# A change to a kernel

A Trainium2 kernel in raw Bass. Each change is traced through the code before it is run; then its result is given, and at the end why.

## The inputs

From the reference program:

~~~python
D_MODEL = 1024
BATCH = 1
SEQ = 256
DEPTH = 2
N_A = DEPTH // 2
N_B = DEPTH - N_A
HEAD_DIM = 64
CHUNK = 128
N_SG = 12
SG_WIDTH = N_SG * HEAD_DIM
DIL_PAIRS = ((128, 1), (512, 4), (2048, 16))
HEADS_PER_DIL = 4
N_DIL_HEADS = HEADS_PER_DIL * len(DIL_PAIRS)
DIL_Q_WIDTH = N_DIL_HEADS * HEAD_DIM
DIL_OUT_WIDTH = HEADS_PER_DIL * HEAD_DIM
N_MEM = 256
MEM_HEADS = 4
MEM_WIDTH = MEM_HEADS * HEAD_DIM
N_EXPERTS = 16
N_EXPERT_GROUPS = 4
EXPERTS_PER_GROUP = N_EXPERTS // N_EXPERT_GROUPS
TOP_K = 2
D_EXPERT = 1024
MOE_BLOCK = 128
ALPHA = (2 * DEPTH) ** 0.25
BETA = (8 * DEPTH) ** -0.25
LN_EPS = 1e-5
ATT_SCALE = 1.0 / math.sqrt(HEAD_DIM)
RET_HEADS = 8
RET_DK = 64
RET_DV = 128
RET_CHUNK = 128
RET_THETA = 10000.0
DSA_HEADS = 8
DSA_DIM = 64
ROT_DIM = DSA_DIM // 4
ROPE_THETA = 500000.0
IDX_HEADS = 4
IDX_DIM = 64
TOPK_MAX = 256
Q_BLOCK = 128
RWKV_HEADS = 8
RWKV_DIM = 64
DECAY_LORA = 64
AAA_LORA = 64
GATE_LORA = 128
RWKV_GN_EPS = 64e-5
D_FF = 2816
RMS_EPS = 1e-6
def setup_inputs(seed=0):
    out = dict(first_inputs(seed))
    for name, value in second_inputs(seed + 1).items():
        if name != "x":
            out[name + "_2"] = value
    return out
def setup_inputs(seed=0):
    import zlib
    import numpy as np
    out = dict(_drawn_inputs(seed))
    spreads = {}
    factors = {'sg_ln_g': 7.659,
     'sg_ln_b': 3.231,
     'norm_ffa_2': 2.7,
     'rwkv_w2_2': 8.0,
     'rwkv_a0_2': 2.848,
     'rwkv_k_k_2': 26.378,
     'rwkv_k_a_2': 5.21,
     'rwkv_ln_w_2': 16.819,
     'rwkv_ln_b_2': 23.986,
     'norm_ffb_2': 4.198,
     'norm_final_2': 22.842}
    for name, (base, spread) in spreads.items():
        noise = np.random.default_rng([zlib.crc32(name.encode()), seed]).standard_normal(out[name].shape)
        drawn = base * np.exp(spread * noise) if base else spread * noise
        out[name] = __import__('jax').numpy.asarray(drawn.astype(out[name].dtype))
    for name, factor in factors.items():
        out[name] = (out[name] * factor).astype(out[name].dtype)
    return out
~~~

## The kernel

This version passes the check below. Parts that the changes do not touch are left out, as marked.

~~~python
from contextlib import ExitStack
import math
import numpy as np
import concourse.bass as bass
from concourse import mybir
F32 = mybir.dt.float32
F32R = mybir.dt.float32r
I32 = mybir.dt.int32
ALU = mybir.AluOpType
ACT = mybir.ActivationFunctionType
AX = mybir.AxisListType
P = 128
D = 1024
KC = D // P
SEQ = 256
T = SEQ // P
LAYERS = 2
# ... lines 18 to 35 left out
ALPHA = (2 * LAYERS) ** 0.25
# ... lines 37 to 45 left out
BANKS = 4
BLK = 256
# ... lines 48 to 76 left out
def constants():
# ... lines 78 to 115 left out
    for name, rot, theta in (("ret", HD, 10000.0), ("rot", ROT, 500000.0)):
        inv = (f(theta) ** (-np.arange(0, rot, 2, dtype=f) / f(rot))).astype(f)
        ang = (np.arange(SEQ, dtype=f)[:, None] * inv[None, :]).astype(f)
        for fn, g in (("cos", np.cos), ("sin", np.sin)):
            v = g(ang.astype(np.float64)).astype(f).reshape(T, P, rot // 2).transpose(1, 0, 2)
            two[f"{name}_{fn}"] = v.reshape(P, -1)
    out = []
    for part in (one, two):
        at, n, cols = {}, 0, []
        for name, v in part.items():
            at[name] = (n, n + v.shape[1])
            n += v.shape[1]
            cols.append(np.ascontiguousarray(v, f))
        out.append((at, np.ascontiguousarray(np.concatenate(cols, 1))))
# ... lines 130 to 144 left out
    def take(self):
        place, turn = self.n % self.size, self.n // self.size
        self.n += 1
        return place, turn
# ... lines 149 to 151 left out
def build(nc, a, out, regions=("A", "moe0", "B", "moe1", "two"), layers_two=LAYERS):
    (c1_at, _), (c2_at, _) = constants()
    NC = max(max(v[1] for v in c1_at.values()), max(v[1] for v in c2_at.values()))
    with ExitStack() as ctx:
# ... lines 156 to 165 left out
        X = sb("x_tok", [P, T, D])
# ... lines 167 to 172 left out
        ps = ctx.enter_context(nc.psum_tensor("psum", [P, 8, 512], F32))
# ... lines 174 to 206 left out
        SEMS = {r: stage_semaphores("_" + r, slots) for r, slots in RING_OF.items()}
        s_full, s_free, s_slot, s_acc_full, s_acc_free, s_used, s_v2p, s_a2p, s_v2a, s_a2v = SEMS["A"]
# ... lines 209 to 227 left out
        class Engine:
# ... lines 229 to 298 left out
            def skip(self, k=1):
                self.pieces.n += k
            def take(self):
                return self.pieces.take()[0]
            def filled(self):
                return self.pieces.value((self.pieces.n - 1) // BANKS + 1)
            def emptied(self):
                return self.pieces.value((self.pieces.n - 1) // BANKS + 1)
            def read_out(self, n):
                return self.pieces.value(n // BANKS + 2)
        class Tensor(Engine):
            def pad(self):
                while self.pieces.n % BANKS:
                    b = self.take()
                    self.e.wait_ge(s_free[b], self.emptied())
# ... lines 314 to 318 left out
            def transposes(self, blocks):
                b = self.take()
                self.e.wait_ge(s_free[b], self.emptied())
                for lo, src, rows, cols in blocks:
                    last = nc.tensor.transpose(ps[0:cols, b, lo:lo + rows], src, ident[0:rows, 0:rows])
# ... lines 324 to 329 left out
            def gemm_tok(self, act, kc=KC, n=BLK, col=0, width=None, slot=None, first_inc=None):
                if slot is None:
# ... lines 332 to 334 left out
                self.e.wait_ge(s_free[b], self.emptied())
                width = width or n
                w = ring[:, slot, :kc * width].rearrange("p (k n) -> p k n", n=width)
                for t in range(T):
                    for k in range(kc):
                        last = self.mm(ps[:, b, t * BLK:t * BLK + n], act[:, k, t * P:(t + 1) * P],
                                       w[:, k, col:col + n], start=(k == 0), stop=(k == kc - 1))
# ... lines 342 to 345 left out
            def gemm_chan(self, act, ready=None):
# ... lines 347 to 349 left out
                self.e.wait_ge(s_free[b], self.emptied())
# ... lines 351 to 358 left out
        class Stream(Engine):
# ... lines 360 to 374 left out
            def load(self, src, n, width):
                s, r = self.jobs.take()
                self.wait_slot(() if self.before is None else (EXPERT_SLOTS - SLOTS + s,))
# ... lines 378 to 386 left out
            def empty(self, jobs):
                for _ in range(jobs):
# ... lines 389 to 393 left out
        class Relay(Engine):
            def freed(self, jobs=1, pieces=1):
                for _ in range(pieces):
                    b, r = self.pieces.take()
                self.e.wait_ge(s_full[b], self.pieces.value(r + 1))
                self.jobs.n += jobs
                self.e.sem_inc(s_used, jobs)
# ... lines 401 to 412 left out
            def sync(self):
                self.e.drain()
# ... lines 415 to 443 left out
        CAT, CAT_H = view(lay.at, KC, SEQ), lay(KC, SEQ, of=W_parts)
        CAT_L, X_L, MEM_H, MEM_L = (view(lo, KC, SEQ, of=W_parts) for lo in (3584, 5632, 0, 7680))
# ... lines 446 to 457 left out
        LSUM, MX, NMX, RCP = (tiny(DIL_HEADS, T) for _ in range(4))
        ST, MVAR, RSTD = tiny(T, 12, 6)[:, :, 0:4, :], tiny(T, 2), tiny(T)
# ... lines 460 to 468 left out
        LG, PR, SEL, E01, GATES, POS, PSEL = (tiny(T, EXPERTS) for _ in range(7))
# ... lines 470 to 478 left out
        B_X_L, B_CAT_L = view(0, KC, SEQ, of=W_parts), view(11776, 4, SEQ, of=W_parts)
# ... lines 480 to 488 left out
        def rows_of(h):
            return slice((h % 2) * HD, (h % 2) * HD + HD)
# ... lines 491 to 495 left out
        def copy_channels(en, mine, dst, n_chunks, gain=None, bias=None):
            for i, c in enumerate(range(0, n_chunks, 2)):
                if i % 2 != mine:
                    en.skip()
                    continue
# ... lines 501 to 503 left out
                for j in range(m):
                    src, o = ps[:, b, j * SEQ:(j + 1) * SEQ], dst[:, c + j, :]
                    if gain is not None:
# ... lines 507 to 517 left out
        def pe_turn_tokens(src=H, ready=None):
            entry = pe.pieces.n
            banks = [pe.take() for _ in range(KC // 2)]
# ... lines 521 to 532 left out
        def chunk_ready(entry, k):
            if k % 2 == 0:
                pe.e.wait_ge(s_free[(entry + k // 2) % BANKS], pe.read_out(entry + k // 2))
        def pe_scores(heads, q, k, first_inc=None):
            for h in heads:
                b = pe.take()
                pe.e.wait_ge(s_free[b], pe.emptied())
# ... lines 540 to 545 left out
        def v_scores(heads, probs, bias=None):
            for h in heads:
                b = v.take()
                v.e.wait_ge(s_full[b], v.filled())
                if bias is None:
                    nc.vector.tensor_reduce(MX[:, h, :], heads2(b), AX.X, ALU.max)
                    v.sync()
                    nc.vector.tensor_scalar(NMX[:, h, :], MX[:, h, :], -SCALE, None, ALU.mult).then_inc(s_v2a, 1)
                    continue
# ... lines 555 to 560 left out
                nc.vector.tensor_reduce(MX[:, h, :], BUF["scores"][:, i], AX.X, ALU.max)
                v.sync()
                nc.vector.tensor_scalar(NMX[:, h, :], MX[:, h, :], -1.0, None, ALU.mult).then_inc(s_v2a, 1)
            if bias is not None:
                v.e.wait_ge(s_a2v, v.c["a2v"].next(2))
            else:
                for n in range(v.pieces.n - len(heads), v.pieces.n):
                    v.e.wait_ge(s_free[(n) % BANKS], v.read_out(n))
# ... lines 569 to 594 left out
        def pe_values(heads, probs, val, out_head, first, final, bank0=4):
# ... lines 596 to 601 left out
            def values(h, i, n):
                pe.e.wait_ge(s_free[(n) % BANKS], pe.read_out(n))
# ... lines 604 to 626 left out
        def v_norm(buf, n, eps, gain=None, bias=None):
            sub = n // 256 if n % 512 else n // 512
            w = n // sub
            for t in range(T):
                for i in range(sub):
                    nc.vector.bn_stats(ST[:, t, i, :], buf[:, t, i * w:(i + 1) * w])
            v.sync()
            for t in range(T):
                nc.vector.bn_aggr(MVAR[:, t, :], ST[:, t, 0:sub, :])
# ... lines 636 to 645 left out
        def s_root(x=None):
            s.e.wait_ge(s_v2a, s.c["v2a"].next())
            x = RSTD[:, :] if x is None else x
            nc.scalar.activation(x, x, ACT.Sqrt).then_inc(s_a2v, 1)
        def v_root_of(t):
            nc.vector.bn_aggr(MVAR[:, t, :], ST[:, t, :, :]).then_inc(s_v2a, 1)
# ... lines 652 to 654 left out
                nc.scalar.activation(RSTD[:, t:t + 1], MVAR[:, t, 1:2], ACT.Sqrt, bias=LNEPS[:, :]).then_inc(s_a2v, 1)
        def s_root_table():
            nc.scalar.activation(READY[:, :], EPS[:, :], ACT.Sqrt)
        def v_rstd(t):
# ... lines 659 to 666 stand in the diff
        def v_gain_and_bias(loads):
            v.e.wait_ge(s_load["gb"], 16 * loads)
            v.sync()
            for t in range(T):
                nc.vector.tensor_tensor(X[:, t, :], X[:, t, :], GB[:, 0, :], ALU.mult)
            v.sync()
            for t in range(T):
                nc.vector.tensor_tensor(X[:, t, :], X[:, t, :], GB[:, 1, :], ALU.add)
        def s_load_gb(gain, bias, n):
            s.e.wait_ge(s_v2a, s.c["v2a"].next())
            for j, x in enumerate((gain, bias) if bias is not None else (gain,)):
# ... lines 678 to 689 left out
        def copy_piece(en, dst):
            b = en.take()
            en.e.wait_ge(s_full[b], en.filled())
            if en is s:
                nc.scalar.activation(dst, heads2(b), ACT.Copy).then_inc(s_free[b], 1)
            else:
                nc.vector.tensor_copy(dst, heads2(b)).then_inc(s_free[b], 1)
        def v_take_acc(dst):
# ... lines 698 to 704 stand in the diff
                v.e.wait_ge(s_full[b], v.filled())
                x = X[:, :, i * BLK:(i + 1) * BLK]
                nc.vector.scalar_tensor_tensor(x, x, ALPHA, heads2(b), ALU.mult, ALU.add).then_inc(s_free[b], 1)
# ... lines 708 to 720 stand in the diff
                v.sync()
                nc.vector.bn_aggr(MVAR[:, t, :], ST[:, t, 0:2, :]).then_inc(s_v2a, 1)
        def v_residual(n_pieces, factor=ALPHA, first=0):
            for i in range(first, first + n_pieces):
                b = v.take()
                v.e.wait_ge(s_full[b], v.filled())
                x = X[:, :, i * BLK:(i + 1) * BLK]
                nc.vector.scalar_tensor_tensor(x, x, factor, heads2(b), ALU.mult, ALU.add).then_inc(s_free[b], 1)
        def pe_a():
# ... lines 730 to 736 left out
            pe.to_channels(X, KC)
# ... lines 738 to 748 left out
            pe.e.wait_ge(s_free[(q_piece) % BANKS], pe.read_out(q_piece))
            pe_scores(MH, mem_q, mem_k(0))
            pe.e.wait_ge(s_v2p, pe.c["v2p"].next())
            for i in range(3):
                b = pe.take()
                pe.e.wait_ge(s_free[b], pe.emptied())
# ... lines 755 to 760 left out
            pe_values(MH, PRB, mem_v(0), lambda h: h, True, True)
            pe.e.wait_ge(s_v2p, pe.c["v2p"].next())
            pe.to_channels(UG, 6)
# ... lines 764 to 772 stand in the diff
            s.e.dma_start(X[:, :, :], a["x"].rearrange("(t p) n -> p t n", p=P)).then_inc(s_load["x"], 16)
            s_part_high()
            s_high(MEM_H, None)
            s_part_high()
# ... lines 777 to 796 left out
            copy_piece(s, MV[1])
            s_part_high()
            s_values(MH)
            s_load_gb(a["ln1_g"][0], a["ln1_b"][0], D)
# ... lines 801 to 807 stand in the diff
            v_low(MEM_L, MEM_H, None)
            v_part_low()
            v_part_low()
            v.skip()
            v_low(X_L, XH, None)
            for _ in range(8):
# ... lines 814 to 854 left out
            nc.vector.tensor_copy(CAT_H[:, 6:8, :], mem_out)
            v.sync()
            nc.vector.tensor_tensor(CAT_L[:, 6:8, :], mem_out, f32(CAT_H[:, 6:8, :]), ALU.subtract).then_inc(s_acc_free, 1)
            v_low(CAT_L, CAT_H, None, 6)
            v_residual_and_stats(lambda i: i < 2 and v_part_low())
        def g_a():
            g.skip(4)
            g.freed()
            g.skip(4)
            for _ in range(1 + 7):
                g.freed()
            g.skip(4)
            g.freed()
# ... lines 868 to 875 stand in the diff
            sp.blocks(a["w_mem_v"][0], 0, MEM_W)
            sp.blocks(a["w_in_a"], 0, (RAW - 2) * BLK)
            sp.e.dma_start(C[:, P:a["tables1"].shape[1]], a["tables1"][:, P:]).then_inc(s_load["tables1"], 16)
            sp.e.dma_start(SGW[:, :, :], a["sg_w"].rearrange("g p q -> p g q")).then_inc(s_load["sgw"], 16)
# ... lines 880 to 891 left out
        def pe_b():
            pe.stage("B")
            pe_params()
            entry = pe_turn_tokens(X)
            x = (XH, B_X_L)
            pe_chan(x, entry)
            for _ in range(4):
                pe_chan(x)
            q_piece = pe.pieces.n - 2
            pe.e.wait_ge(s_free[q_piece % BANKS], pe.read_out(q_piece))
            pe_scores(MH, mem_q, mem_k(1))
            for _ in range(2):
                pe_chan(x)
            for n in range(2):
                pe.e.wait_ge(s_free[(pe.pieces.n - 1 - n) % BANKS], pe.read_out(pe.pieces.n - 1 - n))
# ... lines 907 to 913 left out
            def values(h, n):
                pe.e.wait_ge(s_free[n % BANKS], pe.read_out(n))
# ... lines 916 to 925 left out
            for h in range(DIL_HEADS):
                n = turned(h)
                if h:
                    if (h - 1) % DIL_OUT == 0:
                        done = v_pieces[(h - 1) // DIL_OUT]
                        pe.e.wait_ge(s_free[done % BANKS], pe.read_out(done))
# ... lines 932 to 941 left out
            for d in range(3):
                b = pe.take()
                pe.e.wait_ge(s_free[b], pe.emptied())
# ... lines 945 to 951 left out
                last.then_inc(s_full[b], 1)
            pe_values(MH[2:], PRB, mem_v(1), lambda h: h, False, True, 7)
            pe.e.wait_ge(s_acc_free, pe.c["accf"].value(pe.c["accf"].n + 2))
# ... lines 955 to 960 stand in the diff
                        for k in range(4):
                            last = products(ps[:, b, t * BLK:(t + 1) * BLK],
# ... lines 963 to 968 stand in the diff
            s_root_table()
            s_stds()
            s_part_high()
            gain, bias = norm_col("ln2_g", 0), norm_col("ln2_b", 0)
            for i in (1, 0, 3, 2):
                y = B_Y[i]
                if i % 2:
                    s.skip(2)
                    b, full = (s.pieces.n - 1) % BANKS, s.filled()
                    s.e.wait_ge(s_full[b], full)
# ... lines 979 to 1031 left out
            s_values(MH[:2])
            for d in range(3):
                b = s.take()
                s.e.wait_ge(s_full[b], s.filled())
# ... lines 1036 to 1047 stand in the diff
            for i in range(KC // 2):
                banks.append(v.take())
                if i % 2 == 0:
                    v.e.wait_ge(s_full[banks[i]], v.filled())
# ... lines 1052 to 1082 left out
            def softmax_head(h):
# ... lines 1084 to 1090 left out
                nc.vector.tensor_reduce(MX[:, h, :], SBUFF[:, h % 2], AX.X, ALU.max)
# ... lines 1092 to 1133 left out
            for d in range(3):
                b = v.take()
                v.e.wait_ge(s_free[b], v.read_out(v.pieces.n - 1))
# ... lines 1137 to 1142 left out
            nc.vector.tensor_copy(flat(CAT_H[:, 0:2, :]), DIL_RATES[:, 0, :])
            v.sync()
            nc.vector.tensor_tensor(flat(B_CAT_L[:, 0:2, :]), DIL_RATES[:, 0, :], flat(f32(CAT_H[:, 0:2, :])),
# ... lines 1146 to 1148 left out
            nc.vector.tensor_copy(flat(CAT_H[:, 2:4, :]), ps[:, 7, :])
            v.sync()
            nc.vector.tensor_tensor(flat(B_CAT_L[:, 2:4, :]), ps[:, 7, :], flat(f32(CAT_H[:, 2:4, :])),
                                    ALU.subtract).then_inc(s_acc_free, 1)
            v_residual_and_stats()
        def g_b():
            g.stage("B")
            g.skip(5)
            for _ in range(5):
                g.freed()
            g.skip(4)
            for _ in range(2):
                g.freed()
            g.skip(3)
            g.freed()
            for h in range(DIL_HEADS):
                g.skip(2 if h + 3 < DIL_HEADS else 1)
# ... lines 1166 to 1173 stand in the diff
            sp.blocks(a["w_k_shared"], 0, SG)
            sp.blocks(a["w_v_shared"], 0, SG)
            for c in (0, 512):
                sp.load(a["w_out_b"][:, c:c + 512], 4, 512)
# ... lines 1178 to 1186 left out
        def pe_moe(l):
            pe.stage(f"moe{l}")
            entry = pe_turn_tokens(X)
# ... lines 1190 to 1192 left out
            pe.e.wait_ge(s_free[b], pe.emptied())
# ... lines 1194 to 1207 left out
            pe.e.wait_ge(s_free[b], pe.emptied())
# ... lines 1209 to 1216 left out
            def two_pieces():
                opened = [pe.take() for _ in range(2)]
                for b in opened:
                    pe.e.wait_ge(s_free[b], pe.emptied())
                return opened
            def step(j, opened, act, first=None):
                rows = []
                for e in range(2):
                    if first is None:
# ... lines 1226 to 1242 left out
            def gather(i):
                b = pe.take()
                pe.e.wait_ge(s_free[b], pe.emptied())
                for kk in range(4):
                    for t in range(T):
                        last = pe.mm(ps[:, b, kk * P:(kk + 1) * P], pair_rows(X[:, t, :], i * 4 + kk), PM[:, t, :],
                                     start=(t == 0), stop=(t == T - 1))
                last.then_inc(s_full[b], 1)
                return pe.pieces.n - 1
# ... lines 1252 to 1266 stand in the diff
            def down(last):
                up_piece = pe.pieces.n - 2
                pe.e.wait_ge(s_v2p, pe.c["v2p"].next())
                gathered = [] if last else [gather(0)]
                turned = []
                for i in range(2):
                    read(up_piece + i)
                    pe.transposes([(jj * P, pair_rows(HG, i * 4 + jj), P, P) for jj in range(4)])
                    turned.append(pe.pieces.n - 1)
                if not last:
                    gathered.append(gather(1))
                for t in range(T):
                    pe.transposes([(0, PG[:, t, :], P, P)])
                for piece in turned:
                    read(piece)
# ... lines 1282 to 1285 left out
                gate = None if last else begin(gathered)
                for t in range(T):
                    read(down_piece - 2 + t)
# ... lines 1289 to 1291 left out
                if last:
                    for half in range(2):
                        read(down_piece + half)
# ... lines 1295 to 1297 left out
                else:
                    for half in range(2):
                        read(down_piece + half)
                        for t in range(T):
                            scatter(t, half)
                return gate
            pe.e.wait_ge(s_v2p, pe.c["v2p"].next())
            rest(begin([gather(0), gather(1)]), 0)
            loops(pe, l, later_pairs(pe), lambda i: rest(down(False)))
# ... lines 1307 to 1336 left out
            evict(flat(XG[:, 0:4, :]))
            s.skip()
            loops(s, l, later_pairs(s), lambda i: pair(False))
            pair(True)
# ... lines 1341 to 1348 stand in the diff
            v_gain_and_bias(4 + 4 * l)
            b = v.take()
            v.e.wait_ge(s_full[b], v.filled())
            logits = ps[:, b, 0:T * EXPERTS].rearrange("p (t n) -> p t n", t=T)
            nc.vector.tensor_reduce(MX[:, 0, :], logits, AX.X, ALU.max)
# ... lines 1354 to 1361 left out
            nc.vector.tensor_reduce(LSUM[:, 0, :], PR[:, :, :], AX.X, ALU.add)
# ... lines 1363 to 1411 left out
            nc.vector.tensor_reduce(LSUM[:, 0, :], GATES[:, :, :], AX.X, ALU.add)
# ... lines 1413 to 1421 left out
            nc.vector.tensor_reduce(CNT[:, 0:1], ps[:, b, 32:48], AX.X, ALU.max).then_inc(s_free[b], 1)
# ... lines 1423 to 1426 left out
            def places(pr):
                cols = bass.ds(pr * 2, 2)
                nc.vector.tensor_copy(POS2[:, :, :], PSEL[:, :, cols])
                nc.vector.tensor_copy(GT2[:, :, :], GATES[:, :, cols])
                v.sync()
                nc.vector.tensor_scalar(PSEL[:, :, cols], POS2[:, :, :], -float(CAP), None, ALU.add)
# ... lines 1433 to 1447 left out
            def pair(i, last):
# ... lines 1449 to 1456 left out
                for half in range(2):
                    b = v.take()
                    v.e.wait_ge(s_full[b], v.filled())
                    gate = v.pieces.n - 3
                    v.e.wait_ge(s_free[gate % BANKS], v.read_out(gate))
# ... lines 1462 to 1473 left out
            nc.vector.tensor_reduce(CNT[:, 4:5], CNT[:, 1:SEQ // CAP], AX.X, ALU.add)
# ... lines 1475 to 1480 left out
        def g_moe(l):
            g.stage(f"moe{l}")
            g.skip(6 + 2)
            def steps_done(n):
                for _ in range(n):
# ... lines 1486 to 1488 left out
            def down(last):
                g.skip(4 if last else 6)
                steps_done(3)
                g.freed(2, 2)
            def gate_and_up():
                steps_done(6)
                g.freed(2, 2)
                g.freed(2, 2)
# ... lines 1497 to 1596 left out
        def v_rms(between=None):
            for t in range(T):
# ... lines 1599 to 1601 left out
                nc.vector.tensor_scalar(H[:, t, :], X[:, t, :], RSTD[:, t:t + 1], None, ALU.mult).then_inc(s_v2p, 1)
                if t == 0 and between is not None:
                    between()
        def s_rate(t):
            s.e.wait_ge(s_x, s.c["x"].next())
            nc.scalar.activation(H[:, t, :], X[:, t, :], ACT.Square, accum_out=SS[:, t:t + 1])
# ... lines 1608 to 1622 left out
        def v_part_low(in_h=False):
            sl = v.job()
            buf, _ = v.high(in_h)
            v.e.wait_ge(s_hi, v.c["hi"].next())
            nc.vector.tensor_tensor(ring_parts[:, sl, :], ring[:, sl, :], f32(HIGH[buf]), ALU.subtract).then_inc(s_split, 1)
        def pe_parts(n, in_h=False):
            pe.e.wait_ge(s_split, pe.c["split"].next())
            sl = pe.job()
            buf, _ = pe.high(in_h)
            return [x.rearrange("p (k n) -> p k n", n=n) for x in (HIGH[buf], ring_parts[:, sl, :])]
# ... lines 1633 to 1641 left out
        def products(out, lhs, rhs, start, stop):
            pe.mm(out, lhs[0], rhs[0], start=start, stop=False)
            pe.mm(out, lhs[0], rhs[1], start=False, stop=False)
            return pe.mm(out, lhs[1], rhs[0], start=False, stop=stop)
        def pe_tok(act, entry=None, first_inc=None):
            w = pe_parts(BLK)
            b = pe.take()
            pe.e.wait_ge(s_free[b], pe.emptied())
            for t in range(T):
                for k in range(KC):
                    if entry is not None and t == 0:
                        chunk_ready(entry, k)
                    last = products(ps[:, b, t * BLK:(t + 1) * BLK], [x[:, k, t * P:(t + 1) * P] for x in act],
                                    [x[:, k, :] for x in w], k == 0, k == KC - 1)
# ... lines 1656 to 1661 stand in the diff
            pe.e.wait_ge(s_free[b], pe.emptied())
            for j in range(2):
                for k in range(KC):
                    if entry is not None and j == 0:
                        chunk_ready(entry, k)
                    last = products(ps[:, b, j * SEQ:(j + 1) * SEQ], [x[:, k, j * P:(j + 1) * P] for x in w],
                                    [x[:, k, :] for x in act], k == 0, k == KC - 1)
            last.then_inc(s_full[b], 1)
        def s_high(dst, gain, n_chunks=KC):
            for c in range(0, n_chunks, 2):
                b = s.take()
                s.e.wait_ge(s_full[b], s.filled())
                for j in range(2):
                    last = nc.scalar.activation(dst[:, c + j, :], ps[:, b, j * SEQ:(j + 1) * SEQ], ACT.Copy,
                                                scale=1.0 if gain is None else gain[:, c + j:c + j + 1])
                last.then_inc(s_a2v, 1)
        def v_low(dst, high, gain, n_chunks=KC):
            for c in range(0, n_chunks, 2):
                b = v.take()
                v.e.wait_ge(s_a2v, v.c["a2v"].next())
                for j in range(2):
                    if gain is not None:
# ... lines 1684 to 1686 left out
                if gain is None:
# ... lines 1688 to 1692 left out
        def pe_ffn():
            entry = pe_turn_tokens(X, s_x)
            pe.e.wait_ge(s_acc_free, pe.c["accf"].next())
            done = [0]
            def spread_rates():
                pe.e.wait_ge(s_v2p, pe.c["v2p"].next())
                b = pe.take()
                pe.e.wait_ge(s_free[b], pe.emptied())
# ... lines 1701 to 1704 left out
            def part(n):
                done[0] += 1
                return pe_parts(n, done[0] % 4 == 0)
            def down(i):
# ... lines 1709 to 1711 left out
                for t, j in [(t, j) for t in range(T) for j in range(2)] if final else \
# ... lines 1713 to 1715 left out
                    for half in range(2):
                        last = products(ps[:, 4 + 2 * t + half, :], h,
# ... lines 1718 to 1723 left out
            for i in range(FF_STEPS):
                w = [part(BLK), part(BLK)]
                for j in range(2):
                    b = pe.take()
                    pe.e.wait_ge(s_free[b], pe.emptied())
                    for half in range(2):
                        for k in range(KC):
                            if i == 0 and j == 0 and half == 0:
                                chunk_ready(entry, k)
                            last = products(ps[:, b, half * SEQ:(half + 1) * SEQ],
# ... lines 1734 to 1747 left out
        def s_ffn(gain, ahead=None):
# ... lines 1749 to 1752 left out
            for i in range(FF_STEPS):
                for _ in range(ff_jobs(i + 1)):
# ... lines 1755 to 1762 left out
            if ahead is not None:
                ahead()
# ... lines 1765 to 1770 left out
        def v_ffn(gain, ahead=None):
# ... lines 1772 to 1774 left out
            for i in range(FF_STEPS):
                for _ in range(ff_jobs(i + 1)):
# ... lines 1777 to 1788 left out
                for j, (b, full) in enumerate(banks):
                    v.e.wait_ge(s_full[b], full)
                    nc.vector.tensor_tensor(FTMP[:, j, :], ps[:, b, 0:SEQ], RATE[:, :], ALU.mult).then_inc(s_v2a, 1)
                v.sync()
                for j, (b, _) in enumerate(banks):
# ... lines 1794 to 1801 left out
            if ahead is not None:
                ahead()
            for t in range(T):
                v.e.wait_ge(s_acc_full, v.c["acc"].next())
                nc.vector.scalar_tensor_tensor(
                    X[:, t, :], ps[:, 4 + 2 * t:6 + 2 * t, :].rearrange("p a b -> p (a b)"), HALF_RATE[:, t:t + 1],
                    X[:, t, :], ALU.mult, ALU.add).then_inc(s_x, 1)
            v.sync()
            nc.vector.nop().then_inc(s_acc_free, 1)
        def g_ffn():
            g.skip(4)
            for i in range(FF_STEPS):
                g.freed(2, 2 if i else 3)
# ... lines 1815 to 1859 left out
        def gate_cols(n):
            return slice(n * BLK, (n + 1) * BLK)
# ... lines 1862 to 1865 left out
        def s_merge_retention():
            for n in range(4):
                s_ahead(18 + 2 * n, 19 + 2 * n)
                if n >= 2:
                    s.e.wait_ge(s_free[(s.pieces.n - 3) % BANKS], s.read_out(s.pieces.n - 3))
# ... lines 1871 to 1874 left out
        def v_merge_retention(n):
# ... lines 1876 to 1878 left out
            v.e.wait_ge(s_free[(v.pieces.n - 2) % BANKS], v.read_out(v.pieces.n - 2))
            nc.vector.tensor_tensor(H[:, :, gate_cols(n)], GATEB[:, n % 2], heads2(b), ALU.mult).then_inc(s_free[b], 1)
        def g_merge_retention():
            for n in range(4):
                g.freed()
                g.freed()
        sparse_slot = {}
        def pe_merge_sparse(n):
            pe_tok((XH, XLM))
            sparse_slot[0] = pe.gemm_tok(YTS, kc=4, col=(n % 2) * BLK, width=2 * BLK,
# ... lines 1889 to 1899 left out
        def v_merge_sparse(n):
# ... lines 1901 to 1903 left out
            v.e.wait_ge(s_free[(v.pieces.n - 2) % BANKS], v.read_out(v.pieces.n - 2))
            v_add_gated(n, b, GATES_S[n], MTMPS[:, :, :])
            v.sync()
        def g_merge_sparse(n):
            if n % 2:
                g.freed(2, 2)
            else:
                g.freed()
                g.skip()
        def pe_merge_rwkv():
            for n in range(4):
                slot = pe.gemm_tok(YO, kc=4, col=(n % 2) * BLK, width=2 * BLK, slot=slot if n % 2 else None)
# ... lines 1916 to 1932 left out
        def g_merge_rwkv():
            for _ in range(4):
# ... lines 1935 to 1937 left out
            g.freed(1, 2)
            g.freed(1, 2)
# ... lines 1940 to 1956 left out
        def pe_retention(entry):
# ... lines 1958 to 1961 left out
            for n in range(4):
                pe.e.wait_ge(s_free[(pe.pieces.n - 1 - n) % BANKS], pe.read_out(pe.pieces.n - 1 - n))
            def scores(h):
                b = pe.take()
                pe.e.wait_ge(s_free[b], pe.emptied())
# ... lines 1967 to 1971 left out
            for h0 in range(0, RH, 2):
                b = pe.take()
                pe.e.wait_ge(s_free[b], pe.emptied())
                for h in (h0, h0 + 1):
                    pe.e.wait_ge(s_free[(num[h]) % BANKS], pe.read_out(num[h]))
# ... lines 1977 to 1986 left out
            for _ in range(4):
# ... lines 1988 to 2045 left out
        def v_retention():
# ... lines 2047 to 2081 left out
            v.e.wait_ge(s_free[(v.pieces.n - 1) % BANKS], v.read_out(v.pieces.n - 1))
# ... lines 2083 to 2085 left out
            nc.vector.tensor_reduce(RSS[:, :, :], RQKT.rearrange("p t (h n) -> p t h n", h=RH), AX.X, ALU.add)
# ... lines 2087 to 2096 left out
        def g_retention():
            for _ in range(12):
                g.freed()
            g.skip(4 + 12)
            for _ in range(4):
                g.freed()
# ... lines 2103 to 2105 left out
        def pe_sparse():
            pe.e.wait_ge(s_v2p, pe.c["v2p"].next())
            pe.to_channels(DT, KC)
            for n in range(4):
                pe.e.wait_ge(s_free[(pe.pieces.n - 1 - n) % BANKS], pe.read_out(pe.pieces.n - 1 - n))
# ... lines 2111 to 2119 left out
            def values(h, n):
                pe.e.wait_ge(s_free[n % BANKS], pe.read_out(n))
# ... lines 2122 to 2160 left out
        def v_sparse():
# ... lines 2162 to 2196 left out
            def softmax_head(h):
# ... lines 2198 to 2204 left out
                nc.vector.tensor_reduce(MX[:, h, :], DSB[:, h % 2], AX.X, ALU.max)
# ... lines 2206 to 2227 left out
        def g_sparse():
# ... lines 2229 to 2231 left out
            g.freed()
# ... lines 2233 to 2237 left out
        def pe_headsum(src, n_chunks=4):
            pe.e.wait_ge(s_v2p, pe.c["v2p"].next())
            for c in range(0, n_chunks, 2):
                b = pe.take()
                pe.e.wait_ge(s_free[b], pe.emptied())
                pe.mm(ps[:, b, :], head_sum, flat(src[:, c:c + 2, :]), start=True, stop=True).then_inc(s_full[b], 1)
        def pe_headsum_of_tokens(src):
            pe.e.wait_ge(s_v2p, pe.c["v2p"].next())
            b = pe.take()
            pe.e.wait_ge(s_free[b], pe.emptied())
# ... lines 2248 to 2252 left out
        def pe_to_heads(src):
            pe.e.wait_ge(s_v2p, pe.c["v2p"].next())
            for c in range(0, 4, 2):
                b = pe.take()
                pe.e.wait_ge(s_free[b], pe.emptied())
# ... lines 2258 to 2273 left out
        def chunk_rows(n):
            return slice((n % 2) * CH, (n % 2) * CH + CH)
        def pe_rwkv():
            gates_done = [0, None]
            def gate_products(count):
                for i in range(gates_done[0], gates_done[0] + count):
# ... lines 2280 to 2282 left out
                    if i % (T * KC) == 0:
                        gates_done[1] = pe_parts(BLK)
                    last = products(ps[:, 4 + n, t * BLK:(t + 1) * BLK], [x[:, k, t * P:(t + 1) * P] for x in (XH, XLM)],
# ... lines 2286 to 2288 left out
                gates_done[0] += count
            for _ in range(RW_CHUNKS // 2 - 1):
# ... lines 2291 to 2297 left out
            for t in range(T):
                b = pe.take()
                pe.e.wait_ge(s_free[b], pe.emptied())
                pe.mm(ps[:, b, :], LR[0:64, 0, t * P:(t + 1) * P], LORA[0:64, :], start=True, stop=False)
                pe.mm(ps[:, b, :], ones2[0:1, :], W0R[0:1, :], start=False, stop=True).then_inc(s_full[b], 1)
            for c in range(0, 4, 2):
                b = pe.take()
                pe.e.wait_ge(s_free[b], pe.emptied())
# ... lines 2306 to 2309 left out
            for c in range(0, 4, 2):
                b = pe.take()
                pe.e.wait_ge(s_free[b], pe.emptied())
# ... lines 2313 to 2316 left out
            pe.e.wait_ge(s_free[(pe.pieces.n - 6) % BANKS], pe.read_out(pe.pieces.n - 6))
            pe.e.wait_ge(s_free[(pe.pieces.n - 5) % BANKS], pe.read_out(pe.pieces.n - 5))
            for m in (1, 0):
                for c in range(0, 4, 2):
                    b = pe.take()
                    pe.e.wait_ge(s_free[b], pe.emptied())
# ... lines 2323 to 2337 left out
            for h in range(WH):
                b = pe.take()
                pe.e.wait_ge(s_free[b], pe.emptied())
                for i in range(2):
                    for n in range(N_CH):
                        tok = slice(n * CH, (n + 1) * CH)
# ... lines 2344 to 2348 left out
            def product(lhs, rhs, i):
                b = pe.take()
                pe.e.wait_ge(s_free[b], pe.emptied())
                for j in range(8):
                    for n in range(2):
                        Q = chunk_rows(n)
                        last = pe.mm(ps[Q, b, j * CH:(j + 1) * CH], lhs[Q, i + j, :],
                                     ident[Q, Q] if rhs is None else rhs[Q, i + j, :], start=True, stop=True)
                last.then_inc(s_full[b], 1)
                return pe.pieces.n - 1
            def settled(k=2):
                for n in range(k):
                    pe.e.wait_ge(s_free[(pe.pieces.n - 1 - n) % BANKS], pe.read_out(pe.pieces.n - 1 - n))
# ... lines 2362 to 2366 left out
            for lv in range(1, n_levels):
                pe.e.wait_ge(s_v2p, pe.c["v2p"].next())
                y_at = {}
                for i in (0, WH):
                    if x_at[i] % BANKS != pe.pieces.n % BANKS:
                        pe.e.wait_ge(s_free[x_at[i] % BANKS], pe.read_out(x_at[i]))
                    y_at[i] = product(AM, XM, i)
                for i in (0, WH):
                    pe.e.wait_ge(s_free[y_at[i] % BANKS], pe.read_out(y_at[i]))
# ... lines 2376 to 2379 left out
            for t in range(T):
                b = pe.take()
                pe.e.wait_ge(s_free[b], pe.emptied())
# ... lines 2383 to 2388 left out
            for n in range(2):
                b = pe.take()
                Q = chunk_rows(n)
                pe.e.wait_ge(s_free[b], pe.emptied())
# ... lines 2393 to 2399 left out
            for n in range(N_CH):
                q, t = (n % 2) * CH, n // 2
                Q = slice(q, q + CH)
                tok = slice(n * CH, (n + 1) * CH)
                if n:
                    for odd in range(2):
                        b = pe.take()
                        pe.e.wait_ge(s_free[b], pe.emptied())
# ... lines 2408 to 2412 left out
                    pe.e.wait_ge(s_free[b], pe.emptied())
# ... lines 2414 to 2419 left out
                    pe.e.wait_ge(s_free[(pe.pieces.n - 3) % BANKS], pe.read_out(pe.pieces.n - 3))
                    pe.e.wait_ge(s_free[(pe.pieces.n - 2) % BANKS], pe.read_out(pe.pieces.n - 2))
                b = pe.take()
                pe.e.wait_ge(s_free[b], pe.emptied())
# ... lines 2424 to 2429 left out
                if n < N_CH - 1:
                    b = pe.take()
                    pe.e.wait_ge(s_free[b], pe.emptied())
                    for h in range(WH):
                        hs = slice(h * HD, (h + 1) * HD)
# ... lines 2435 to 2439 left out
                pe.e.wait_ge(s_free[b], pe.emptied())
# ... lines 2441 to 2457 left out
        def s_rwkv():
# ... lines 2459 to 2523 left out
            for n in range(N_CH):
                Q = slice((n % 2) * CH, (n % 2) * CH + CH)
# ... lines 2526 to 2551 left out
        def v_rwkv():
# ... lines 2553 to 2568 left out
            for n in (rates, rates + 1):
                v.e.wait_ge(s_free[n % BANKS], v.read_out(n))
# ... lines 2571 to 2655 left out
            for n in range(N_CH):
                Q = slice((n % 2) * CH, (n % 2) * CH + CH)
# ... lines 2658 to 2717 left out
        def g_rwkv():
            for _ in range(6):
                g.freed()
# ... lines 2721 to 2772 left out
        def v_two():
# ... lines 2774 to 2778 left out
            v_add_experts(1)
            v.e.wait_ge(s_load["gb"], 160)
            for t in range(T):
                v_rstd(t)
                nc.vector.scalar_tensor_tensor(X[:, t, :], X[:, t, :], MVAR[:, t, 0:1], GB[:, 0, :],
                                               ALU.subtract, ALU.mult)
                v.sync()
                nc.vector.scalar_tensor_tensor(X[:, t, :], X[:, t, :], RSTD[:, t:t + 1], GB[:, 1, :],
                                               ALU.mult, ALU.add).then_inc(s_x, 1)
            for l in range(layers_two):
# ... lines 2789 to 2805 left out
                for t in range(T):
                    last = X[:, t, 3 * BLK:4 * BLK]
# ... lines 2808 to 2812 left out
            for t in range(T):
# ... lines 2814 to 2816 left out
                nc.vector.scalar_tensor_tensor(X[:, t, :], X[:, t, :], RSTD[:, t:t + 1], GB[:, 0, :],
# ... lines 2818 to 2858 left out
        def _(e):
            program(pe, "pe")
        @block.vector
        def _(e):
# ... lines 2863 to 2872 left out
        def _(e):
            program(s, "s")
        @block.gpsimd
        def _(e):
# ... lines 2877 to 2881 left out
        def _(e):
            program(sp, "sp")
            for t in range(T):
                e.wait_ge(s_result, t + 1)
                e.dma_start(out[t * P:(t + 1) * P, :], X[:, t, :]).then_inc(s_out, 16)
# ... lines 2887 to 2899 left out
    (_, tables1), (_, tables2) = constants()
# ... lines 2901 to 2918 left out
~~~

## The check

Each version is built for the chip and then run in the instruction-level simulator with its race detector on. The run must end, and the outputs must be finite and agree with the reference within bounds. A version can fail by a data race, a semaphore race, a deadlock, NaN or inf, wrong values, a read of memory that it has not written, or a refusal by the build. The simulator fills memory that was never written with NaN and refuses most reads of bytes that still belong to an earlier tile.

## Change 1, to the kernel above

~~~diff
--- before.py
+++ after.py
@@ -659,8 +659,7 @@
             v.e.wait_ge(s_a2v, v.c["a2v"].next())
             nc.vector.reciprocal(RSTD[:, t:t + 1], RSTD[:, t:t + 1])
             v.sync()
-        def v_hats():
-            for t in range(T):
+        def v_hat(t):
                 v_rstd(t)
                 nc.vector.tensor_scalar(X[:, t, :], X[:, t, :], MVAR[:, t, 0:1], RSTD[:, t:t + 1],
                                         ALU.subtract, ALU.mult).then_inc(s_v2p, 1)
@@ -698,7 +697,7 @@
             v.e.wait_ge(s_acc_full, v.c["acc"].next())
             nc.vector.tensor_copy(dst, ps[:, 4, :].rearrange("p (c n) -> p c n", n=SEQ)).then_inc(s_acc_free, 1)
         def v_residual_and_stats(ahead=None):
-            for i in range(4):
+            for i in range(3):
                 if ahead is not None:
                     ahead(i)
                 b = v.take()
@@ -708,13 +707,29 @@
                 v.sync()
                 for t in range(T):
                     nc.vector.bn_stats(ST[:, t, i, :], x[:, t, :])
-            v.sync()
-        def v_add_experts(l):
+            if ahead is not None:
+                ahead(3)
+            for t in range(T):
+                b = v.take()
+                left[t] = (b, s_full[b], v.filled(), s_free[b])
+            v_left(0)
+        left = {}
+        def v_left(t):
+            b, full, count, free = left[t]
+            v.e.wait_ge(full, count)
+            x = X[:, t, 3 * BLK:4 * BLK]
+            nc.vector.scalar_tensor_tensor(x, x, ALPHA, ps[:, b, 0:BLK], ALU.mult, ALU.add).then_inc(free, 1)
+            v.sync()
+            nc.vector.bn_stats(ST[:, t, 3, :], x)
+            v.sync()
+        def v_add_experts(l, between=None):
             for t in range(T):
                 v.e.wait_ge(SEMS[f"moe{l}"][3], t + 1)
                 nc.vector.scalar_tensor_tensor(
                     X[:, t, :], X[:, t, :], ALPHA, ps[:, 4 + 2 * t:6 + 2 * t, :].rearrange("p a b -> p (a b)"),
                     ALU.mult, ALU.add)
+                if t == 1 and between is not None:
+                    between()
                 v.sync()
                 for i in range(2):
                     nc.vector.bn_stats(ST[:, t, i, :], X[:, t, i * 512:(i + 1) * 512])
@@ -764,9 +779,11 @@
             for n in range(3):
                 pe.e.wait_ge(s_free[(pe.pieces.n - 1 - n) % BANKS], pe.read_out(pe.pieces.n - 1 - n))
             pe.e.wait_ge(s_acc_free, pe.c["accf"].peek())
-            for n in range(4):
+            for n in range(3):
                 pe_tok((CAT_H, CAT_L), first_inc=None if n else s_room)
-            pe.e.wait_ge(s_free[(pe.pieces.n - 1) % BANKS], pe.read_out(pe.pieces.n - 1))
+            pe_last_block(pe_parts(BLK), slice(0, BLK), (CAT_H, CAT_L), KC)
+            for n in (pe.pieces.n - 2, pe.pieces.n - 1):
+                pe.e.wait_ge(s_free[n % BANKS], pe.read_out(n))
         def s_a():
             s.e.dma_start(C[:, 0:P], a["tables1"][:, 0:P]).then_inc(s_load["ident"], 16)
             s.e.dma_start(H[:, :, :], a["mem"].rearrange("(t p) n -> p t n", p=P)).then_inc(s_load["mem"], 16)
@@ -801,7 +818,7 @@
             s_high(CAT_H, None, 6)
             s_root_table()
             s_part_high()
-            s.skip(4)
+            s.skip(5)
         def v_a():
             v_gb_free()
             v_part_low()
@@ -868,8 +885,9 @@
             g.skip(4 + 3)
             g.freed()
             g.skip(4 + 3)
-            for _ in range(4):
+            for _ in range(3):
                 g.freed()
+            g.freed(1, 2)
         def sp_a():
             sp.blocks(a["w_mem_k"][0], 0, MEM_W)
             sp.e.wait_ge(s_load["mem"], 16)
@@ -955,6 +973,9 @@
             for i in range(2):
                 w = pe_parts(2 * BLK)
                 for j in range(2):
+                    if i + j == 2:
+                        pe_last_block(w, slice(BLK, 2 * BLK), (CAT_H, B_CAT_L), 4)
+                        continue
                     b = pe.take()
                     pe.e.wait_ge(s_free[b], pe.emptied())
                     for t in range(T):
@@ -963,6 +984,8 @@
                                             [z[:, k, t * P:(t + 1) * P] for z in (CAT_H, B_CAT_L)],
                                             [z[:, k, j * BLK:(j + 1) * BLK] for z in w], k == 0, k == 3)
                     last.then_inc(s_full[b], 1)
+            for n in (pe.pieces.n - 2, pe.pieces.n - 1):
+                pe.e.wait_ge(s_free[n % BANKS], pe.read_out(n))
         def s_b():
             s.stage("B")
             s.skip()
@@ -1036,12 +1059,12 @@
                 nc.scalar.activation(DIL_RATES[:, d, :], ps[:, b, :], ACT.Copy).then_inc(s_free[b], 1)
             s_values(MH[2:])
             s_root_table()
-            s.skip(4)
+            s.skip(5)
         def v_b():
             v.stage("B")
             v_params()
-            v_add_experts(0)
-            v_hats()
+            v_add_experts(0, lambda: v_hat(0))
+            v_hat(1)
             v_part_low()
             gain, bias = norm_col("ln2_g", 0), norm_col("ln2_b", 0)
             banks = []
@@ -1166,8 +1189,8 @@
                 if h in v_block_at:
                     g.freed()
             g.skip(2 + 3 + 2)
-            for _ in range(2):
-                g.freed(1, 2)
+            g.freed(1, 2)
+            g.freed(1, 3)
         def sp_b():
             sp.stage("B")
             sp.blocks(a["w_in_b"], 0, DIL_HEADS * HD + MEM_W)
@@ -1252,15 +1275,17 @@
             def read(piece):
                 pe.e.wait_ge(s_free[piece % BANKS], pe.read_out(piece))
             def begin(gathered):
-                for piece in gathered:
-                    read(piece)
+                read(gathered[0])
                 gate = two_pieces()
                 step(0, gate, XG)
-                return gate
-            def rest(gate, ahead=None):
+                return gate, gathered[1]
+            def rest(begun, ahead=None):
+                gate, second_half = begun
                 up = two_pieces()
                 step(0, up, XG)
                 for j in range(1, 4):
+                    if j == 2:
+                        read(second_half)
                     first = ahead if j == 3 else None
                     step(j, gate, XG, first)
                     step(j, up, XG, first if first is None else first + 2)
@@ -1341,8 +1366,10 @@
         def v_moe(l):
             v.stage(f"moe{l}")
             v_root_of(0)
+            v_hat(0)
+            v_left(1)
             v_root_of(1)
-            v_hats()
+            v_hat(1)
             copy_channels(v, 1, XT, KC, norm_col("ln1_g", l), norm_col("ln1_b", l))
             nc.vector.memset(GSUM[:, :, :], PAD_LOW)
             nc.vector.memset(WORK2[:, :, :], PAD_LOW)
@@ -1656,6 +1683,14 @@
                     if first_inc and t == 0 and k == 0:
                         last.then_inc(first_inc, 1)
             last.then_inc(s_full[b], 1)
+        def pe_last_block(w, cols, act, kc):
+            for t in range(T):
+                b = pe.take()
+                pe.e.wait_ge(s_free[b], pe.emptied())
+                for k in range(kc):
+                    last = products(ps[:, b, 0:BLK], [x[:, k, t * P:(t + 1) * P] for x in act],
+                                    [x[:, k, cols] for x in w], k == 0, k == kc - 1)
+                last.then_inc(s_full[b], 1)
         def pe_chan(act, entry=None):
             w = pe_parts(BLK)
             b = pe.take()
~~~

### Trace

1. Hunks in order.
- `v_hats` becomes `v_hat(t)`: RSTD, MVAR, X, `s_a2v`, `s_v2p`.
- `v_residual_and_stats` covers three pieces, then takes two more. It stores (bank, full, count, free) in `left` and runs `v_left(0)`.
- `v_add_experts` gains `between`, called at t == 1.
- `pe_a`: three `pe_tok`, then `pe_last_block`, then waits on two frees.
- `s_a` and `s_b`: `skip(5)`.
- `g_a`: three `freed()` and a `freed(1, 2)`. `g_b`: `freed(1, 2)` and `freed(1, 3)`.
- `pe_b`: the i = 1, j = 1 block is split, and two free waits are added.
- `v_b`: `v_hat(0)` runs inside the experts' addition.
- `pe_moe`: `begin` reads one gather piece, and `rest` reads the other before j = 2.
- `v_moe`: root 0, hat 0, left 1, root 1, hat 1.
- `pe_last_block` is new.

2. Do the piece counts agree in stage A? PE opens 3 + 2 = 5. Vector takes three in the loop and two in the `left` loop, so 5. Scalar skips 5. GpSimd takes 1+1+1+2 = 5. In B, i=0 gives j=0,1 and i=1 gives j=0, which is three pieces. At i=1, j=1, `i + j == 2` sends PE to `pe_last_block` for two more, total 5. At i=0 the sum is at most 1, and i=1, j=0 gives 1, so nothing else is diverted. GpSimd takes 2 + 3, Scalar skips 5, Vector takes 5. Equal.

3. Do the ring jobs agree? In A there are three `pe_tok`, each with a `pe_parts`, plus one explicit `pe_parts(BLK)`: four, against four freed. In B there are two `pe_parts(2 * BLK)` and two freed. `freed(1, 3)` waits only on the full of the last of its pieces. The Trainium skill's tensor page says matmuls complete in program order, so that one wait covers all reads of the slot. The callback was called with 0..3. It is now called with 0, 1, 2 and `ahead(3)`, and its test `i < 2` still gives two parts.

4. Shapes of the new matmuls. In A, w is [P, 8, 256] with cols 0:256. In B, w is [P, k, 512] with cols 256:512 and kc = 4. The lhs is `x[:, k, t*P:(t+1)*P]` and the output `ps[:, b, 0:BLK]` is 256 fp32, half of a 2 KiB bank. The t = 0 and t = 1 groups lie in different banks, each with its own start, so no flag of one touches the other. Vector reads `ps[:, b, 0:BLK]` with x as `X[:, t, 768:1024]`: matching [128, 256] operands, with one PSUM input.

5. Can Vector's read of the t = 0 bank collide with PE writing t = 1? They are consecutive pieces, so with BANKS = 4 the banks differ. Vector waits `full, count` before each read.

6. Does the delayed `v_left(1)` use the right semaphores? It runs after `v.stage("moe0")`, which presumably rebinds `s_full` and `s_free`. The tuple holds the old objects and `v.filled()`, taken right after that piece's own `take()`. The `left` dictionary is overwritten only in B, after moe0 has been issued by the same engine, and moe1 then uses B's entries. The increment goes to A's `s_free[b]`, which is the one PE waits for.

7. Could the next stage's PE write a bank whose old piece is still unread? `v_hat(0)` now raises `s_v2p` before `v_left(1)` reads its bank, so `s_v2p` alone no longer protects it. Both `pe_a` and `pe_b` now end with waits for `pe.pieces.n - 2` and `pe.pieces.n - 1` at `read_out(n)`. The pieces are t = 0 and t = 1, so PE enters moe only after both were read. Earlier pieces were read by Vector before these, in its FIFO order. That hazard is closed.

8. Does that wait make a cycle? PE waits for `v_left(1)`. Vector gets there after `v_hat(0)`, which waits for `s_a2v` from Scalar's Sqrt of t = 0. That Sqrt waits for `s_v2a`, raised by `v_root_of(0)`. The printed Scalar tail of A is a root table, `s_part_high` and `skip(5)`. The last high part depends on earlier PE jobs, whose pieces do not need `v_left(1)`. The start of Scalar's moe is left out; the printed chain has no arrow from it to PE. No cycle appears.

9. Statistics order. For t = 0: `bn_stats` into ST[:, 0, 3], `v.sync()`, then `v_root_of(0)` aggregates four groups. For t = 1: groups 0–2 come from the loop and group 3 from `v_left(1)`, which ends with `v.sync()` before `v_root_of(1)`. The removed final `v.sync()` of the residual is replaced by the syncs in `v_left(0)`. In `v_left`, a drain stands between the write of x and `bn_stats`, a same-engine read-after-write of the kind that the vector page's stale-read warning is about. `v_hat(0)` writes X[:, 0, :] while `v_left(1)` handles X[:, 1, :]: disjoint. MVAR[:, 0] and MVAR[:, 1] are disjoint as well. Increments of `s_v2a` and `s_v2p` still come as t = 0 then t = 1, so counted waits match.

10. `between` in stage B. At t = 1 the STT on X[:, 1, :] is issued, then `v_hat(0)` waits for Scalar's root of t = 0. The aggregate of t = 0 was made in the previous trip, so the root can arrive. `v_hat` contains a `v.sync()`, and after it the loop's own `v.sync()` stands before `bn_stats` of t = 1. X[:, 0, :] was read by its own statistics before its aggregate signalled Scalar. PE's early transposes go to banks 0–3, while Vector's expert reads use banks 4–7. `v_two` passes no `between` and keeps its order.

11. MoE `begin` and `rest`. Is XG's second half read early? In the first use the gathers are pieces m, m+1, gate m+2, m+3, up m+4, m+5. `two_pieces()` for up waits for the free of the banks of m and m+1, so only `step(0, gate)` precedes the eviction of gather 1. In `down(False)` the order is gather0 m, turned m+1, m+2, gather1 m+3, PG m+4, m+5, down m+6, m+7. Opening m+7 reuses the bank of m+3, so gather 1 is evicted before `begin`. The remaining question is step 0's chunks in the first use. Four steps over eight chunks, with gather 0 filling XG[:, 0:4], fit chunks 0–1 for j = 0. The body of `step` is left out, so this is not proved.

12. Types: `begin` returns (gate, gathered[1]); `rest` unpacks `begun`; `down` passes the tuple through, or None when last. The printed callers `rest(begin(...), 0)` and `rest(down(False))` agree. `read(second_half)` names a piece from the same trip, and its count is already a lower bound met earlier, so it cannot block.

13. Weighing: no printed line gives a fault. The riskiest access is `v_left(1)` reading the old stage's bank after `s_v2p` was raised; `for n in (pe.pieces.n - 2, pe.pieces.n - 1)` with its free wait closes it. The residual doubt is the unseen chunk order of `step` and the unseen buffer reuse between stages. The forecast is a pass.

Verdict before the run: it passes the check (chance of passing: 83 in 100).

### Result

The version passed the check. It also gave the right result on a Trainium2 chip.

## Why change 1 passed

A near version failed with a data race:

~~~text
PsumBankConflict: PSUM bank conflict (core 0): PE WRITE(psum) and the earlier DVE READ(psum) both use PSUM bank 2, partitions 0-31, and nothing orders them: the earlier instruction is DVE instruction #428 and engine PE is only synchronized with DVE instructions through #427.
[cut]
~~~

From that version to this one:

~~~diff
--- before.py
+++ after.py
@@ -783,7 +783,6 @@
                 pe_tok((CAT_H, CAT_L), first_inc=None if n else s_room)
             pe_last_block(pe_parts(BLK), slice(0, BLK), (CAT_H, CAT_L), KC)
-            pe_left = [(s_free[n % BANKS], pe.read_out(n)) for n in (pe.pieces.n - 2, pe.pieces.n - 1)]
-            for freed, count in pe_left:
-                pe.e.wait_ge(freed, count)
+            for n in (pe.pieces.n - 2, pe.pieces.n - 1):
+                pe.e.wait_ge(s_free[n % BANKS], pe.read_out(n))
         def s_a():
             s.e.dma_start(C[:, 0:P], a["tables1"][:, 0:P]).then_inc(s_load["ident"], 16)
@@ -986,4 +985,6 @@
                                             [z[:, k, j * BLK:(j + 1) * BLK] for z in w], k == 0, k == 3)
                     last.then_inc(s_full[b], 1)
+            for n in (pe.pieces.n - 2, pe.pieces.n - 1):
+                pe.e.wait_ge(s_free[n % BANKS], pe.read_out(n))
         def s_b():
             s.stage("B")
~~~

The easiest place to break is the end of a stage. `v_left(1)` is deferred into `v_moe`, after `v_hat(0)` has raised `s_v2p`, so Vector still has to read a PSUM bank of the old stage when the next stage's PE program could begin. `SEMS` holds separate semaphores for each stage, so the new stage's `pe.e.wait_ge(s_free[b], pe.emptied())` need not cover a piece of the old stage.

What holds it is the pair of waits at the end of both `pe_a` and `pe_b`: `for n in (pe.pieces.n - 2, pe.pieces.n - 1): pe.e.wait_ge(s_free[n % BANKS], pe.read_out(n))`. `v_left` increments that free semaphore on the reading instruction itself.

The near version had equivalent waits in `pe_a`, through `pe_left`, but none at the end of `pe_b`. Its message reports a PE write to bank 2 against DVE read #428, with PE synchronized only through #427. The waits at the end of `pe_b` are the only ones that the repair adds, so the unordered read is of one of stage B's last two pieces. `v_left(0)` comes before `v_hat(0)` raises `s_v2p`, which leaves `v_left(1)`, read in moe1, against an early PE write of moe1; the message does not name the code lines. The skill's PSUM page gives the rule: two engines on one bank and quadrant must be ordered by a semaphore.

The trace in hindsight. The forecast was right. Step 7 decided it, naming the deferred read, `s_v2p` and the two waits in both stages; step 8 looked for a cycle they might make. Step 6 says "presumably rebinds" because the body of `stage` is left out, and the restart of the counts rests on the same lines. Step 11 left the chunk order of `step` open; the result finds no race there in the simulator, and the chip run gave the right result. Step 8 relied on an unseen start of Scalar's moe; the result settles that no deadlock occurs.

To carry over. When a PSUM read is deferred past a stage boundary where the semaphores change, check at the end of every stage that leaves such a read, not only the first, that PE is ordered after that read before the next stage writes its bank, here by a wait for its free increment.
